# A change to a kernel

A Trainium2 kernel in raw Bass. Each change is traced through the code before it is run; then its result is given, and at the end why.

## The inputs

From the reference program:

~~~python
D_MODEL = 1024
BATCH = 1
SEQ = 1024
DEPTH = 1
DEC_BATCH = 8
DEC_SEQ = 16
PAST_LEN = 1024
CHUNK = 64
Q_BLOCK = 128
HGRN_DK = 128
HGRN_DV = 128
HGRN_HEADS = D_MODEL // HGRN_DK
DIFF_DH = 64
DIFF_HEADS = D_MODEL // (2 * DIFF_DH)
DIFF_SCALE = DIFF_DH ** -0.5
MEM_LEN = 256
MEM_HEADS = 4
MEM_DH = D_MODEL // MEM_HEADS
REL_BUCKETS = 32
REL_MAX_DIST = 128
D_FF = 256 * ((8 * D_MODEL // 3 + 255) // 256)
FFN_CONV = 3
N_BRANCH = 3
BRANCH_W = D_MODEL
RMS_EPS = 1e-6
IN_WIDTHS = (HGRN_HEADS * HGRN_DK, HGRN_HEADS * HGRN_DK, HGRN_HEADS * HGRN_DV, HGRN_HEADS * HGRN_DV,
             DIFF_HEADS * 2 * DIFF_DH, DIFF_HEADS * 2 * DIFF_DH, DIFF_HEADS * 2 * DIFF_DH,
             MEM_HEADS * MEM_DH, N_BRANCH * D_MODEL)
IN_COLS = sum(IN_WIDTHS)
kernel_name = "hybrid_stream_hgrn2_diffattn_step"
_drawn_inputs = setup_inputs
def setup_inputs(seed: int = 0) -> dict:
    key = jax.random.key(seed)
    ks = jax.random.split(key, 32)
    def nrm(k, shape, scale):
        return scale * jax.random.normal(k, shape, jnp.float32)
    return {
        "x_prompt": nrm(ks[0], (BATCH, SEQ, D_MODEL), 1.0),
        "x_sample": nrm(ks[1], (DEC_BATCH, DEC_SEQ, D_MODEL), 1.0),
        "mem_prompt": nrm(ks[2], (BATCH, MEM_LEN, D_MODEL), 1.0),
        "cache_diff_k": nrm(ks[3], (DEPTH, DEC_BATCH, DIFF_HEADS, PAST_LEN, 2 * DIFF_DH), 1.0),
        "cache_diff_v": nrm(ks[4], (DEPTH, DEC_BATCH, DIFF_HEADS, PAST_LEN, 2 * DIFF_DH), 1.0),
        "cache_mem_k": nrm(ks[5], (DEPTH, DEC_BATCH, MEM_HEADS, MEM_LEN, MEM_DH), 1.0),
        "cache_mem_v": nrm(ks[6], (DEPTH, DEC_BATCH, MEM_HEADS, MEM_LEN, MEM_DH), 1.0),
        "state_hgrn": nrm(ks[7], (DEPTH, DEC_BATCH, HGRN_HEADS, HGRN_DK, HGRN_DV), 0.5),
        "state_ffn_conv": nrm(ks[8], (DEPTH, DEC_BATCH, FFN_CONV - 1, 2 * D_FF), 1.0),
        "rel_bias": nrm(ks[9], (REL_BUCKETS, DIFF_HEADS), 0.5),
        "hgrn_lb_logits": nrm(ks[10], (DEPTH + 1, HGRN_HEADS * HGRN_DK), 1.0),
        "norm_attn": 1.0 + nrm(ks[11], (DEPTH, D_MODEL), 0.05),
        "w_in": nrm(ks[12], (DEPTH, D_MODEL, IN_COLS), D_MODEL ** -0.5),
        "hgrn_onorm": 1.0 + nrm(ks[13], (DEPTH, HGRN_DV), 0.05),
        "diff_lambda": nrm(ks[14], (DEPTH, 4, DIFF_DH), 0.1),
        "diff_subln": 1.0 + nrm(ks[15], (DEPTH, 2 * DIFF_DH), 0.05),
        "mem_norm": 1.0 + nrm(ks[16], (DEPTH, D_MODEL), 0.05),
        "w_mem_kv": nrm(ks[17], (DEPTH, D_MODEL, 2 * MEM_HEADS * MEM_DH), D_MODEL ** -0.5),
        "w_branch": nrm(ks[18], (DEPTH, N_BRANCH, BRANCH_W, D_MODEL), BRANCH_W ** -0.5),
        "w_out": nrm(ks[19], (DEPTH, D_MODEL, D_MODEL), D_MODEL ** -0.5),
        "norm_ffn": 1.0 + nrm(ks[20], (DEPTH, D_MODEL), 0.05),
        "w_up": nrm(ks[21], (DEPTH, D_MODEL, 2 * D_FF), D_MODEL ** -0.5),
        "conv_w": nrm(ks[22], (DEPTH, FFN_CONV, 2 * D_FF), FFN_CONV ** -0.5),
        "conv_b": nrm(ks[23], (DEPTH, 2 * D_FF), 0.02),
        "w_down": nrm(ks[24], (DEPTH, D_FF, D_MODEL), D_FF ** -0.5),
        "norm_final": 1.0 + nrm(ks[25], (D_MODEL,), 0.05),
    }
def setup_inputs(seed=0):
    import zlib
    import numpy as np
    out = dict(_drawn_inputs(seed))
    spreads = {}
    factors = {'hgrn_onorm': 3.449, 'conv_b': 4.292, 'diff_subln': 3.769, 'cache_mem_k': 2.784}
    for name, (base, spread) in spreads.items():
        noise = np.random.default_rng([zlib.crc32(name.encode()), seed]).standard_normal(out[name].shape)
        drawn = base * np.exp(spread * noise) if base else spread * noise
        out[name] = jnp.asarray(drawn.astype(out[name].dtype))
    for name, factor in factors.items():
        out[name] = (out[name] * factor).astype(out[name].dtype)
    return out
~~~

## The kernel

This version passes the check below. Parts that the changes do not touch are left out, as marked.

~~~python
import math
from contextlib import ExitStack
import concourse.bass as bass
from concourse import mybir
F32 = mybir.dt.float32
F32R = mybir.dt.float32r
U32 = mybir.dt.uint32
ALU = mybir.AluOpType
ACT = mybir.ActivationFunctionType
AX = mybir.AxisListType
ds = bass.ds
P = 128
D = 1024
KT = D // P
SEQ, DEC_B, DEC_S, PAST = 1024, 8, 16, 1024
ROWS = SEQ + DEC_B * DEC_S
NT = ROWS // P
PT = SEQ // P
NC, CW = 3, ROWS // 3
TPC = CW // P
HEADS, DH = 8, 64
# ... lines 22 to 27 left out
BUCKETS = 32
NEG = -1e30
LAMBDA_INIT = 0.8 - 0.6 * math.exp(0.0)
NREL = 384
W_HQ, W_HF, W_HI, W_HG, W_DQ, W_DK, W_DV, W_MQ, W_GL = (8 * n for n in range(9))
def tiles(ap):
    return ap.rearrange("p (c n) -> p c n", c=NC)
class Count:
    def __init__(self, eng, sem):
        self.eng, self.sem, self.base, self.k, self.i, self.per = eng, sem, 0, 0, 0, 0
# ... lines 38 to 45 left out
    def done(self, ins):
        self.k += 1
        ins.then_inc(self.sem, 1)
        self.eng.wait_ge(self.sem, self.i * self.per + (self.base + self.k))
class Program:
    def __init__(self, nc, ins, outs, consts, scratch):
        self.nc, self.x, self.o, self.c, self.s = nc, ins, outs, consts, scratch
        self.ctx = ExitStack()
        self.w = 0
        self.r = 0
    def sb(self, name, shape, dt=F32, ctx=None):
        return (ctx or self.ctx).enter_context(self.nc.sbuf_tensor(name, shape, dt))
    def sem(self, name):
        return self.ctx.enter_context(self.nc.semaphore(name))
    def setup(self):
# ... lines 61 to 64 left out
        self.ident = self.sb("ident", [P, P])
# ... lines 66 to 68 left out
        self.psum = [self.ctx.enter_context(nc.psum_tensor(f"group{g}", [P, 4, 512], F32)) for g in range(2)]
        self.w_dma = [self.sem("weight_landed0"), self.sem("weight_landed1")]
        self.w_hi, self.w_lo = self.sem("weight_hi_ready"), self.sem("weight_lo_ready")
# ... lines 72 to 77 stand in the diff
        n = self.w + j
        if n >= 2:
            sp.wait_ge(self.w_lo, i * per + (n - 1))
        sp.dma_start(self.wst[:, n % 2, :], view).then_inc(self.w_dma[n % 2], 16)
    def round_w(self, act, j, i=0, per=0):
        n = self.w + j
        act.wait_ge(self.w_dma[n % 2], i * (8 * per) + 16 * (n // 2 + 1))
        act.activation(self.whi[:, n % 2, :], self.wst[:, n % 2, :], ACT.Copy).then_inc(self.w_hi, 1)
    def rest_w(self, pool, j, i=0, per=0):
        n = self.w + j
        pool.wait_ge(self.w_hi, i * per + (n + 1))
        pool.tensor_tensor(self.wlo[:, n % 2, :], self.wst[:, n % 2, :], self.whi[:, n % 2, :].bitcast(F32),
                           ALU.subtract).then_inc(self.w_lo, 1)
    def w_parts(self, pe, j, i=0, per=0):
        n = self.w + j
        pe.wait_ge(self.w_lo, i * per + (n + 1))
        v = [t[:, n % 2, :].rearrange("p (k n) -> p k n", n=P) for t in (self.whi, self.wlo)]
        return v[0], v[1]
    def take(self, pe, k, i=0, per=0):
        r = self.r + k
        pe.wait_ge(self.free[r % 2], i * (per // 2) + (r // 2 + 1))
        return self.psum[r % 2]
    def ready(self, eng, k, i=0, per=0):
        r = self.r + k
        eng.wait_ge(self.full, i * per + (r + 1))
        return self.psum[r % 2]
    def freed(self, ins, k):
        ins.then_inc(self.free[(self.r + k) % 2], 1)
    def gemm_t(self, pe, out, w, x, width=ROWS):
        (wh, wl), (xh, xl) = w, x
        n = width // NC if width == ROWS else width
        for k in range(KT):
            for c in range(width // n):
                cols = slice(c * n, (c + 1) * n)
                o = out[:, c, 0:n]
                pe.matmul(o, wh[:, k, :], xh[:, k, cols], start=(k == 0), stop=False)
                pe.matmul(o, wh[:, k, :], xl[:, k, cols], start=False, stop=False)
                last = pe.matmul(o, wl[:, k, :], xh[:, k, cols], start=False, stop=(k == KT - 1))
        return last
    def next_product(self, pe, j, k):
        self.gemm_t(pe, self.take(pe, k), self.w_parts(pe, j), (self.hhi, self.hlo)).then_inc(self.full, 1)
    def gemm_piece(self, pe, out, w, x, c):
        (wh, wl), (xh, xl) = w, x
        cols = slice(c * CW, (c + 1) * CW)
        for k in range(KT):
            pe.matmul(out, wh[:, k, :], xh[:, k, cols], start=(k == 0), stop=False)
            pe.matmul(out, wh[:, k, :], xl[:, k, cols], start=False, stop=False)
            last = pe.matmul(out, wl[:, k, :], xh[:, k, cols], start=False, stop=(k == KT - 1))
        return last
# ... lines 127 to 141 left out
    def w_in(self, block, i=0, per=0):
        w = self.x["w_in"][0].rearrange("(k p) n -> p k n", p=P)
        return w[:, :, ds(i * (per * P) + block * P, P)] if per else w[:, :, block * P:(block + 1) * P]
def columns(ap):
# ... lines 146 to 154 stand in the diff
    rs = g.sb("x_rstd", [P, NT], ctx=ctx)
# ... lines 156 to 221 stand in the diff
            dve.memset(g.eps[:], EPS).then_inc(base_s, 1)
# ... lines 223 to 229 stand in the diff
                dve.tensor_tensor(lbl[:, n, :], lbl[:, n, :], lbm[:], ALU.subtract).then_inc(lb_sub, 1)
            dve.wait_ge(lb_exp, 1)
            g.dve.done(dve.tensor_tensor(lbm[:], lbl[:, 0, :], lbl[:, 1, :], ALU.add))
            g.dve.done(dve.reciprocal(lbm[:], lbm[:]))
# ... lines 234 to 293 stand in the diff
    def __init__(self, g, names):
        self.g, self.k, self.n, self.base = g, {n: k for k, n in enumerate(names)}, len(names), g.r
        assert len(self.k) == len(names)
    def full_value(self, n, i, ahead=0):
        return i * self.n + (self.base + self.k[n] + 1 + ahead * self.n)
    def take(self, pe, n, i=0):
        r = self.base + self.k[n]
        pe.wait_ge(self.g.free[r % 2], i * (self.n // 2) + (r // 2 + 1))
        return self.g.psum[r % 2]
    def ready(self, eng, n, i=0, ahead=0):
        eng.wait_ge(self.g.full, self.full_value(n, i, ahead))
        return self.g.psum[(self.base + self.k[n]) % 2]
    def freed(self, ins, n):
        ins.then_inc(self.g.free[(self.base + self.k[n]) % 2], 1)
    def freed_value(self, n, i=0, back=0):
        r = self.base + self.k[n]
        return self.g.free[r % 2], i * (self.n // 2) + (r // 2 + 2 - back * (self.n // 2))
    def wait_freed(self, eng, n, i=0, back=0):
        eng.wait_ge(*self.freed_value(n, i, back))
def flat(ap):
# ... lines 314 to 321 stand in the diff
        ("key", "log_decay", "decay0", "decay1", "mixed0", "mixed1", "query_decayed",
         "key_decayed", "key_rows", "value_rows", "scores", "silu_gate", "out_squares", "out", "gate0", "gate1"))
    fg, qq = g.first_q, g.first_k
# ... lines 325 to 334 left out
    consts_in, cb = g.consts, g.cb
    s0_in, out_st, out_ns, out_y = (
        g.sem(n) for n in ("sample_states_in", "states_out", "sample_states_out", "y0_out"))
# ... lines 338 to 348 stand in the diff
    bs = [t.rearrange("p (h g) n -> p h g n", g=2) for t in (ns[:], st[:, 1:])]
    toep = sq[:, 0:P].rearrange("p (h n) -> p h n", h=HEADS)
    chid, shid = sq[:, P:3 * P], sq[:, 3 * P:5 * P].rearrange("p (g n) -> p g n", g=2)
# ... lines 352 to 359 stand in the diff
    riders = dict(zip(("DIAG", "L0", "L1", "VT", "L2", "KD", "L3", "L4", "L5", "L6"),
# ... lines 361 to 371 left out
    with nc.Block() as block:
        @block.sync
# ... lines 374 to 384 stand in the diff
                rows = slice(m * DEC_S, (m + 1) * DEC_S)
                sp.dma_start(bn[rows, :, :], shifted[0:DEC_S, :, 0:P]).then_inc(near_in, 16)
                sp.dma_start(toep[rows, :, :], shifted[0:DEC_S, :, P:P + DEC_S]).then_inc(near_in, 16)
            sp.dma_start(keep[:], g.c["scan_keep"]).then_inc(consts_in, 16)
            sp.dma_start(masks[:], g.c["level_masks"]).then_inc(consts_in, 16)
# ... lines 390 to 420 left out
            for n in range(2):
# ... lines 422 to 425 left out
                for k in range(2):
                    sp.dma_start(tabs[4 * k:4 * k + 4, :, at + P:at + 2 * P].rearrange("h p n -> p h n"),
                                 bs[k][:, :, n, :]).then_inc(tables_out, 16)
            with sp.Fori(0, HEADS - 1) as i:
                head(i, *(g.w_in(n + 1, i, 1) for n in (W_HF, W_HQ, W_HI, W_HG)))
            head(HEADS - 1, g.w_in(W_DQ), g.w_in(W_DK), g.w_in(W_DV), g.w_in(W_DQ + 1), last=True)
            for stored in (out_y, out_st, out_ns, *out_gt):
# ... lines 433 to 451 stand in the diff
            def head(i, last=False):
                def rider(n):
                    dst, src = rider_out(n)
                    return act.activation(dst, src, ACT.Copy)
# ... lines 456 to 485 left out
                    R.freed(act.activation(tiles(fg[:]), ps[:, 0:NC, 0:CW], ACT.Copy, scale=DH ** -0.5), "F")
                    g.round_w(act, W_Q, i, NW)
                else:
                    R.freed(act.activation(tiles(fg[:]), ps[:, 0:NC, 0:CW], ACT.Sigmoid), "F")
# ... lines 490 to 507 left out
                R.freed(act.activation(tiles(qq[:]), ps[:, 0:NC, 0:CW], ACT.Copy), "Q")
# ... lines 509 to 513 left out
                act.activation(sq[:], sq[:], ACT.Exp, scale=-0.5).then_inc(rt_r, 1)
            with act.Fori(0, HEADS - 1) as i:
                head(i)
# ... lines 517 to 542 stand in the diff
                    dve.wait_ge(xl_r, i * LEVELS + (ahead * LEVELS + l - 1))
# ... lines 544 to 547 left out
            def decays(i, ahead):
                lb, lb1, lb1n = (t[:, ds(i + ahead, 1)] for t in (g.lb, g.lb1, g.lb1n))
                h = ahead + 1
                if ahead:
                    R.wait_freed(dve, "F", i)
# ... lines 553 to 559 stand in the diff
                dve.wait_ge(logf_r, i + h)
                dve.tensor_tensor_scan(bb[:], keep[:], fg[:], 0.0, ALU.mult, ALU.add).then_inc(b_r, 1)
# ... lines 562 to 570 left out
            def scores(n, m, nt, i, ahead=0):
# ... lines 572 to 589 left out
                R.freed(dve.tensor_copy(dst, src), n)
            def opening(i, ahead):
                if ahead:
# ... lines 593 to 599 stand in the diff
                difference(3, i, ahead)
                scores("DIAG", 0, NT, i, ahead)
            def head(i, last=False):
# ... lines 603 to 632 left out
                dve.wait_ge(rt_r, i + 1)
                dve.scalar_tensor_tensor(ob[:], ob[:], onorm[:], sq[:], ALU.mult, ALU.mult).then_inc(y1_r, 1)
                dve.wait_ge(y1_r, i + 1)
                dve.wait_ge(gs_r, i + 1)
# ... lines 637 to 642 stand in the diff
        @block.gpsimd
        def _(pool):
            pool.wait_ge(consts_in, cb + 96)
# ... lines 646 to 685 left out
        def _(pe):
            def head(i):
                def take(n):
                    ps = R.take(pe, n, i)
                    if n in riders:
                        p, c = riders[n]
                        w = g.w_parts(pe, p, i, NW)
                        return ps, g.gemm_piece(pe, ps[:, 3, 0:CW], w, (g.hhi, g.hlo), c)
                    return ps, None
# ... lines 695 to 756 left out
                product("Q", W_Q)
                ps, _ = take("MS")
                pe.wait_ge(sq_r, i + 1)
# ... lines 760 to 769 stand in the diff
            g.next_product(pe, 2 + HEADS * NW, HEADS * R.n)
    g.r += HEADS * R.n
    g.cb += 96
    g.w += HEADS * NW
    ctx.close()
def diff_phase(g):
    nc = g.nc
    ctx = ExitStack()
    vr, ot, sq, gt, qn, kn, vt = (g.sb(n, [P, ROWS], ctx=ctx) for n in (
        "diff_v_rows", "diff_out", "diff_squares", "diff_gate", "next_q", "next_k", "next_v"))
    qq, kk = g.first_q, g.first_k
# ... lines 781 to 788 left out
    qb = g.sb("query_blocks", [P, DEC_B, 2 * DEC_S], ctx=ctx)
# ... lines 790 to 793 left out
# ... lines 794 to 800 stand in the diff
    kc_in, vc_in = [g.sem(f"cached_k{n}_in") for n in range(len(kbuf))], [g.sem(f"cached_v{n}_in") for n in range(2)]
# ... lines 802 to 805 left out
    (over_r, nm_r, w_r, sq_r, rs_r, y_r, gt_r) = (g.sem(n) for n in (
        "next_head_copied", "row_max_ready", "weights_ready", "diff_squares_ready",
        "diff_rstd_ready", "y1_ready", "diff_gate_ready"))
    NQ = PT
    NW = 4
    first = 3
    before = Results(g, ["V"])
    g.r += before.n
    R = Results(g, ["S0", "VT", "S1", "KR", "S2", "T0", "S3", "T1", "S4", "T2", "S5", "T3", "S6", "T4", "S7", "T5",
# ... lines 815 to 824 stand in the diff
# ... lines 825 to 828 left out
    with nc.Block() as block:
# ... lines 830 to 909 left out
        def _(act):
# ... lines 911 to 918 left out
            def head(i, lead=False, last=False):
                def result(n):
                    return R.ready(act, n, i)
                def rider_out(piece):
# ... lines 923 to 925 left out
                    buf, scale = ((qn, DH ** -0.5), (kn, 1.0), (vt, 1.0), (gt, 1.0))[p]
                    if piece == 2 * NC:
                        act.wait_ge(out_k, i * 32 + 64)
# ... lines 929 to 937 stand in the diff
# ... lines 938 to 1000 left out
                act.activation(sq[:, SEQ:], ot[:, SEQ:], ACT.Square).then_inc(sq_r, 1)
# ... lines 1002 to 1008 stand in the diff
# ... lines 1009 to 1012 left out
# ... lines 1013 to 1025 stand in the diff
            g.dve.done(dve.tensor_scalar(cf[:, 0, 0:1], mrow[:, 0:1], 1.0, None, ALU.mult))
            dve.tensor_reduce(lsum, dl[:, :, 0, :], AX.X, ALU.add).then_inc(lam_r, 1)
            dve.wait_ge(lexp_r, 1)
# ... lines 1029 to 1106 left out
        def _(pool):
# ... lines 1108 to 1119 left out
            def hand_over_samples(i):
                pool.sem_inc(pool_turn, 1)
                copy(kk[:, SEQ:], kn[:, SEQ:], i, 3)
# ... lines 1123 to 1129 stand in the diff
            with pool.Fori(0, HEADS - 1) as i:
# ... lines 1131 to 1137 stand in the diff
                hand_over_samples(i + 1)
                g.rest_w(pool, first + 5, i, NW)
            g.rest_w(pool, first + 2, HEADS - 1, NW)
        @block.tensor
        def _(pe):
            def head(i, last=False):
                def take(n):
                    return R.take(pe, n, i)
                def ride(a, b):
                    for step in range(a, b):
                        piece, at = divmod(step, STEPS)
                        p, c = divmod(piece, NC)
                        if not rides(piece, last):
                            continue
# ... lines 1152 to 1164 stand in the diff
                    for a in range(0, keys(t), 512):
# ... lines 1166 to 1266 left out
def mem_phase(g):
    nc = g.nc
    ctx = ExitStack()
    MT = MEM // P
    mq, yc = (g.sb(n, [P, 2, ROWS], ctx=ctx) for n in ("mem_q", "mem_out"))
    mk, mkr, mvr, ps_s, pt_s, qp = (g.sb(n, [P, 2, 256], ctx=ctx) for n in (
        "mem_kt", "mem_k_rows", "mem_v_rows", "sample_probs", "sample_probs_t", "mem_query_blocks"))
# ... lines 1274 to 1276 left out
    mx, sm, ms, ss = (g.sb(n, [P, PT], ctx=ctx) for n in ("mem_row_max", "mem_row_sum", "mem_sample_max",
                                                         "mem_sample_sum"))
    gcol = g.sb("mem_norm_col", [P, KT], ctx=ctx)
    rows, tmp = pr[:].rearrange("p (t a) n -> p t (a n)", t=MT), flat(pt[:]).rearrange("p (k n) -> p k n", k=KT)
# ... lines 1281 to 1289 stand in the diff
    NW = 6
    first = 2
    W_K, W_V, W_Q = (first, first + 1), (first + 2, first + 3), (first + 4, first + 5)
    pre = Results(g, ["Q0", "N", "Q1"])
# ... lines 1294 to 1302 left out
    with nc.Block() as block:
# ... lines 1304 to 1343 left out
        def _(act):
# ... lines 1345 to 1347 left out
            act.wait_ge(consts_in, cb + 32)
            for t in range(MT):
# ... lines 1350 to 1356 stand in the diff
            pre.freed(act.activation(tiles(mq[:, 1, :]), ps[:, 0:NC, 0:CW], ACT.Copy, scale=MD ** -0.5), "Q1")
            g.round_w(act, W_K[1])
# ... lines 1359 to 1428 left out
            for stored in (out_y, out_mk, out_mv):
# ... lines 1430 to 1436 stand in the diff
            dve.wait_ge(root_r, 1)
            g.dve.done(dve.reciprocal(mx[:, 0:MT], mx[:, 0:MT]))
            for t in range(MT):
                dve.tensor_scalar(rows[:, t, :], rows[:, t, :], mx[:, t:t + 1], None, ALU.mult).then_inc(scaled, 1)
            ps = pre.ready(dve, "N")
            for t in range(MT):
                cols = slice(t * P, (t + 1) * P)
# ... lines 1444 to 1512 left out
                def take(n):
                    ps = R.take(pe, n, r)
                    if n in riders and not last:
                        return ps, query(ps, 3, *riders[n])
                    return ps, None
# ... lines 1518 to 1613 left out
def up_product(pe, ps, w, ahi, alo, free, arriving=None):
# ... lines 1615 to 1626 left out
    ctx = ExitStack()
# ... lines 1628 to 1630 left out
    gcol = g.sb("norm_ffn_col", [P, KT], ctx=ctx)
    xc = yst[:, 0:2].rearrange("p c (t n) -> p c t n", n=P)
    sq, rs, acc = yst[:, 2:4], yst[:, 6], yst[:, 7]
    tmp = [yst[:, k] for k in (4, 5, 0, 1)]
# ... lines 1635 to 1645 left out
    consts_in, cb = g.consts, g.cb
    mhi_r, mlo_r, sq_r, zero_r, acc_r, rs_r, h_tmp, h_hi = (g.sem(n) for n in (
        "merged_hi", "merged_lo", "x2_squares_ready", "sum_zeroed", "squares_summed", "x2_rstd_ready",
        "h2_full_ready", "h2_hi"))
    h_lo = [g.sem("h2_lo_even"), g.sem("h2_lo_odd")]
# ... lines 1651 to 1677 left out
            def load_x(i, c):
                cols = ds(i * (2 * P) + c * P, P)
                sp.dma_start(xc[:, c, 0:PT, :], g.x["x_prompt"][0].rearrange("(t p) d -> p t d", p=P)[:, :, cols])\
                    .then_inc(x_in[c], 16)
                sp.dma_start(xc[:, c, PT, :], g.x["x_sample"].rearrange("b s d -> (b s) d")[:, cols])\
                    .then_inc(x_in[c], 16)
# ... lines 1684 to 1906 left out
    def wait(self, eng, sem, per, k, back=0):
# ... lines 1908 to 1910 left out
def ffn_phase(g, ahi, alo, xt, vec):
    nc = g.nc
    ctx = ExitStack()
# ... lines 1914 to 1916 left out
    EXT = S0 + DEC_B * SW
# ... lines 1918 to 1924 left out
    cb = [g.sb(n, [P, EXT], ctx=ctx) for n in ("conv_gate", "conv_value")]
# ... lines 1926 to 1929 left out
    zero_r, pad_r, c0_r, c1_r, c2_r, silu_r, a_r, hi_r, lo_r, new_r, dhi_r, dlo_r = (
        g.sem(n) for n in (
            "up_zeroed", "pads_ready", "tap0_done", "tap1_done", "tap2_done", "ffn_silu_ready",
            "ffn_product_ready", "ffn_hi_ready", "ffn_lo_ready", "new_conv_ready", "down_hi_ready", "down_lo_ready"))
# ... lines 1934 to 1946 left out
    ss, rs = (g.sb(n, [P, NT], ctx=ctx) for n in ("x3_sum", "x3_rstd"))
    rows = [t[:, 0:D] for t in (*ext, *cb)]
    grow = g.wst[:, 0, :]
    consts_in, base = g.consts, g.cb
    sq_r, rs_r = g.sem("x3_squares_ready"), g.sem("x3_rstd_ready")
# ... lines 1952 to 2290 left out
    hot = (np.arange(BUCKETS)[:, None] == bucket[None, :]).astype(np.float32)
# ... lines 2292 to 2315 left out
def kernel(**inputs):
# ... lines 2317 to 2320 left out
    arrays, ins, consts = {}, {}, {}
    for group, given in ((ins, inputs), (consts, shape_constants())):
        for name, value in given.items():
            a = np.ascontiguousarray(value)
            arrays[f"in_{name}"] = a
            group[name] = nc.dram_tensor(f"in_{name}", a.shape, mybir.dt.from_np(a.dtype), kind="ExternalInput").ap()
# ... lines 2327 to 2331 left out
~~~

## The check

Each version is built for the chip and then run in the instruction-level simulator with its race detector on. The run must end, and the outputs must be finite and agree with the reference within bounds. A version can fail by a data race, a semaphore race, a deadlock, NaN or inf, wrong values, a read of memory that it has not written, or a refusal by the build. The simulator fills memory that was never written with NaN and refuses most reads of bytes that still belong to an earlier tile.

## Change 1, to the kernel above

~~~diff
--- before.py
+++ after.py
@@ -72,6 +72,7 @@
         self.full = self.sem("result_full")
         self.free = [self.sem("group0_free"), self.sem("group1_free")]
         self.consts, self.cb = self.sem("constants_in"), 0
+        self.zeroed = self.sem("buffers_zeroed")
         self.dve = Count(nc.vector, self.sem("dve_chain"))
         self.pool = Count(nc.gpsimd, self.sem("pool_chain"))
     def load_w(self, sp, view, j, i=0, per=0):
@@ -146,9 +147,10 @@
     return ap.rearrange("(k p) -> p k", p=P)
 def norm_phase(g):
     nc = g.nc
+    g.first = ExitStack()
+    g.first_q, g.first_k = (g.sb(n, [P, ROWS], ctx=g.first) for n in ("diff_q", "diff_k"))
     ctx = ExitStack()
-    NX = 4
-    xr = g.sb("x_rows", [P, NX, D], ctx=ctx)
+    xr = g.sb("x_rows", [P, NT, D], ctx=ctx)
     sq = g.sb("x_squares", [P, D], ctx=ctx)
     tmp = g.sb("h_full", [P, 2, KT, P], ctx=ctx)
     ss = g.sb("x_sum", [P, NT], ctx=ctx)
@@ -156,66 +158,88 @@
     gcol = g.sb("norm_attn_col", [P, KT], ctx=ctx)
     lbl = g.sb("lb_logits", [P, 2, KT], ctx=ctx)
     lbm = g.sb("lb_max", [P, KT], ctx=ctx)
-    landed = [g.sem(f"x_landed{n}") for n in range(NX)]
+    landed = [g.sem(f"x_landed{n}") for n in range(4)]
     consts_in, cb = g.consts, g.cb
-    summed, rstd, scaled, h_hi, h_lo, lb_sub, lb_exp = (
-        g.sem(n) for n in ("x_summed", "x_rstd_ready", "x_scaled", "h_hi", "h_lo", "lb_shifted",
+    summed, rstd, scaled, h_hi, lb_sub, lb_exp = (
+        g.sem(n) for n in ("x_summed", "x_rstd_ready", "x_scaled", "h_hi", "lb_shifted",
                            "lb_exp"))
-    base_s = g.sem("base_constants")
+    base_s, lb_in = g.sem("base_constants"), g.sem("lb_logits_in")
     table, spread, hot, brow = (g.sb(n, s, ctx=ctx) for n, s in (
         ("bias_table", [BUCKETS, HEADS]), ("bias_table_spread", [BUCKETS, HEADS, P]), ("bucket_hot", [BUCKETS, NREL]),
         ("bias_rows", [P, HEADS, NREL])))
     bias_in, brow_full, brow_r = (g.sem(n) for n in ("bias_table_in", "bias_row_full", "bias_row_ready"))
     g.brow_out = g.sem("bias_row_out")
+    h_lo = [g.sem("h_lo_even"), g.sem("h_lo_odd")]
+    g.piece_full, g.piece_out = g.sem("piece_full"), g.sem("piece_out")
+    g.piece_bank = [g.psum[n][:, 3, 0:CW] for n in range(2)]
+    pieces = [(p, c) for c in range(NC) for p in range(2)]
+    def bias_bank(h):
+        return g.psum[(g.r + h + 1) % 2][:, 2, 0:NREL]
     def x_rows(t):
         return g.x["x_prompt"][0, t * P:(t + 1) * P, :] if t < PT else \
             g.x["x_sample"].rearrange("b s d -> (b s) d")
     with nc.Block() as block:
         @block.sync
         def _(sp):
-            sp.dma_start(xr[:, 0, :], x_rows(0)).then_inc(landed[0], 16)
+            def load_x(t):
+                if t >= 4:
+                    sp.wait_ge(summed, t - 3)
+                sp.dma_start(xr[:, t, :], x_rows(t)).then_inc(landed[t % 4], 16)
+            load_x(0)
             sp.dma_start(g.ident[:], g.c["ident"]).then_inc(consts_in, 16)
+            load_x(1)
             with nc.allow_non_contiguous_dma(reason="columns of 1024 values"):
                 sp.dma_start(gcol[:], columns(g.x["norm_attn"][0])).then_inc(consts_in, 16)
-                for n in range(2):
-                    sp.dma_start(lbl[:, n, :], columns(g.x["hgrn_lb_logits"][n])).then_inc(consts_in, 16)
+            load_x(2)
+            g.load_w(sp, g.w_in(W_HF), 0)
+            load_x(3)
             sp.dma_start(table[:], g.x["rel_bias"]).then_inc(bias_in, 16)
             sp.dma_start(hot[:], g.c["bucket_hot"]).then_inc(bias_in, 16)
-            for t in range(1, NT):
-                if t >= NX:
-                    sp.wait_ge(g.full, g.r + t - NX + 1)
-                sp.dma_start(xr[:, t % NX, :], x_rows(t)).then_inc(landed[t % NX], 16)
-                if t == NX - 1:
-                    g.load_w(sp, g.w_in(W_HF), 0)
-                    g.load_w(sp, g.w_in(W_HQ), 1)
+            g.load_w(sp, g.w_in(W_HQ), 1)
+            for t in range(4, NT):
+                load_x(t)
+            with nc.allow_non_contiguous_dma(reason="columns of 1024 values"):
+                for n in range(2):
+                    sp.dma_start(lbl[:, n, :], columns(g.x["hgrn_lb_logits"][n])).then_inc(lb_in, 16)
         @block.scalar
         def _(act):
             act.wait_ge(base_s, 3)
-            act.wait_ge(lb_sub, 3)
-            act.activation(lbl[:], lbl[:], ACT.Exp).then_inc(lb_exp, 1)
             def squares(t):
-                act.wait_ge(landed[t % NX], 16 * (t // NX + 1))
+                act.wait_ge(landed[t % 4], 16 * (t // 4 + 1))
                 if t:
                     act.wait_ge(summed, t)
-                act.activation(sq[:], xr[:, t % NX, :], ACT.Square, accum_out=ss[:, t:t + 1]).then_inc(summed, 1)
+                act.activation(sq[:], xr[:, t, :], ACT.Square, accum_out=ss[:, t:t + 1]).then_inc(summed, 1)
+            def bias_row(h):
+                act.wait_ge(brow_full, h + 1)
+                act.activation(brow[:, h, :], bias_bank(h), ACT.Copy).then_inc(brow_r, 1)
+            def piece_out(k):
+                p, c = pieces[k]
+                act.wait_ge(g.piece_full, k + 1)
+                act.activation((g.first_q, g.first_k)[p][:, c * CW:(c + 1) * CW], g.piece_bank[p],
+                               (ACT.Sigmoid, ACT.Copy)[p]).then_inc(g.piece_out, 1)
             squares(0)
             squares(1)
             for t in range(NT):
                 if t + 2 < NT:
                     squares(t + 2)
                 if t in (0, 1):
-                    act.wait_ge(brow_full, t + 1)
-                    for n in range(2):
-                        h = 4 * t + 2 * n
-                        act.activation(brow[:, h:h + 2, :], g.psum[n][:, 2:4, 0:NREL], ACT.Copy).then_inc(brow_r, 1)
-                if t == 1:
-                    act.wait_ge(brow_r, 4)
-                    act.dma_start(g.s["bias_row"].rearrange("h p n -> p h n"), brow[:]).then_inc(g.brow_out, 16)
-                if t == 3:
-                    g.round_w(act, 0)
-                    g.round_w(act, 1)
+                    g.round_w(act, t)
+                if t >= 3:
+                    bias_row(t - 3)
+                if t == 7:
+                    piece_out(0)
                 act.wait_ge(g.free[(g.r + t) % 2], (g.r + t) // 2 + 2)
                 act.activation(g.hhi[:, :, t * P:(t + 1) * P], tmp[:, t % 2], ACT.Copy).then_inc(h_hi, 1)
+            bias_row(HEADS - 2)
+            piece_out(1)
+            bias_row(HEADS - 1)
+            act.wait_ge(brow_r, HEADS)
+            act.dma_start(g.s["bias_row"].rearrange("h p n -> p h n"), brow[:]).then_inc(g.brow_out, 16)
+            act.wait_ge(lb_sub, 3)
+            act.activation(lbl[:], lbl[:], ACT.Exp).then_inc(lb_exp, 1)
+            piece_out(2)
+            piece_out(3)
+            piece_out(4)
         @block.vector
         def _(dve):
             dve.memset(g.ones[:], 1.0 / P).then_inc(base_s, 1)
@@ -223,7 +247,29 @@
             dve.memset(g.mhalf[:], -0.5).then_inc(base_s, 1)
             dve.sem_inc(g.free[0], 1)
             dve.sem_inc(g.free[1], 1)
-            dve.wait_ge(consts_in, cb + 64)
+            dve.wait_ge(consts_in, cb + 32)
+            def scale(t):
+                v = rs[:, t:t + 1]
+                dve.wait_ge(rstd, t + 1)
+                dve.tensor_scalar(xr[:, t, :], xr[:, t, :], v, None, ALU.mult).then_inc(scaled, 1)
+            def rest(t):
+                dve.wait_ge(h_hi, t + 1)
+                cols = slice(t * P, (t + 1) * P)
+                dve.tensor_tensor(g.hlo[:, :, cols], tmp[:, 0], g.hhi[:, :, cols].bitcast(F32), ALU.subtract)\
+                    .then_inc(h_lo[0], 1)
+            scale(0)
+            for t in range(NT):
+                if t + 1 < NT:
+                    scale(t + 1)
+                if t >= 2:
+                    dve.wait_ge(h_lo[t % 2], t // 2)
+                ps = g.ready(dve, t)
+                g.freed(dve.tensor_tensor(tmp[:, t % 2], ps[:, 0:2, :].rearrange("p c (k n) -> p (c k) n", n=P),
+                                          gcol[:].unsqueeze(2).to_broadcast([P, KT, P]), ALU.mult), t)
+                if t % 2:
+                    rest(t - 1)
+            rest(NT - 1)
+            dve.wait_ge(lb_in, 32)
             dve.tensor_tensor(lbm[:], lbl[:, 0, :], lbl[:, 1, :], ALU.max).then_inc(lb_sub, 1)
             dve.wait_ge(lb_sub, 1)
             for n in range(2):
@@ -234,60 +280,63 @@
             g.dve.done(dve.tensor_tensor(g.lb[:], lbl[:, 0, :], lbm[:], ALU.mult))
             g.dve.done(dve.tensor_tensor(g.lb1[:], lbl[:, 1, :], lbm[:], ALU.mult))
             g.dve.done(dve.tensor_scalar(g.lb1n[:], g.lb1[:], -1.0, None, ALU.mult))
-            def scale(t):
-                v = rs[:, t:t + 1]
-                dve.wait_ge(rstd, t + 1)
-                dve.tensor_scalar(xr[:, t % NX, :], xr[:, t % NX, :], v, None, ALU.mult).then_inc(scaled, 1)
-            def rest(t):
-                dve.wait_ge(h_hi, t + 1)
-                cols = slice(t * P, (t + 1) * P)
-                dve.tensor_tensor(g.hlo[:, :, cols], tmp[:, t % 2], g.hhi[:, :, cols].bitcast(F32), ALU.subtract)\
-                    .then_inc(h_lo, 1)
-            scale(0)
-            for t in range(NT):
-                if t + 1 < NT:
-                    scale(t + 1)
-                if t >= 2:
-                    dve.wait_ge(h_lo, t - 1)
-                ps = g.ready(dve, t)
-                g.freed(dve.tensor_tensor(tmp[:, t % 2], ps[:, 0:2, :].rearrange("p c (k n) -> p (c k) n", n=P),
-                                          gcol[:].unsqueeze(2).to_broadcast([P, KT, P]), ALU.mult), t)
-                if t:
-                    rest(t - 1)
-            rest(NT - 1)
         @block.gpsimd
         def _(pool):
+            def rest(t):
+                pool.wait_ge(h_hi, t + 1)
+                cols = slice(t * P, (t + 1) * P)
+                pool.tensor_tensor(g.hlo[:, :, cols], tmp[:, 1], g.hhi[:, :, cols].bitcast(F32), ALU.subtract)\
+                    .then_inc(h_lo[1], 1)
             pool.wait_ge(base_s, 3)
-            pool.wait_ge(bias_in, 32)
-            pool.tensor_scalar(spread[:], table[:].unsqueeze(2).to_broadcast([BUCKETS, HEADS, P]), 1.0, None, ALU.mult)\
-                .then_inc(base_s, 1)
             for t in range(NT):
                 pool.wait_ge(summed, t + 1)
                 v = rs[:, t:t + 1]
                 g.pool.done(pool.tensor_scalar(v, ss[:, t:t + 1], 1.0 / D, EPS, ALU.mult, ALU.add))
                 pool.tensor_tensor(v, v, g.mhalf[:], ALU.pow).then_inc(rstd, 1)
-            g.rest_w(pool, 0)
-            g.rest_w(pool, 1)
+                if t == 1:
+                    pool.wait_ge(bias_in, 32)
+                    pool.tensor_scalar(spread[:], table[:].unsqueeze(2).to_broadcast([BUCKETS, HEADS, P]), 1.0, None,
+                                       ALU.mult).then_inc(base_s, 1)
+                if t in (2, 3):
+                    g.rest_w(pool, t - 2)
+                if t in (3, 5, 7):
+                    rest(t - 2)
+            rest(NT - 2)
         @block.tensor
         def _(pe):
-            pe.wait_ge(consts_in, cb + 64)
+            def bias_row(h):
+                if h == 0:
+                    pe.wait_ge(base_s, 4)
+                if h >= 2:
+                    pe.wait_ge(brow_r, h - 1)
+                pe.matmul(bias_bank(h), spread[:, h, :], hot[:], start=True, stop=True).then_inc(brow_full, 1)
+            def piece(k):
+                p, c = pieces[k]
+                w = g.w_parts(pe, p)
+                pe.wait_ge(h_lo[0], (2, 3, 5)[c])
+                pe.wait_ge(h_lo[1], (1, 3, 4)[c])
+                if c:
+                    pe.wait_ge(g.piece_out, k - 1)
+                g.gemm_piece(pe, g.piece_bank[p], w, (g.hhi, g.hlo), c).then_inc(g.piece_full, 1)
+            pe.wait_ge(consts_in, cb + 32)
             for t in range(NT):
                 pe.wait_ge(scaled, t + 1)
                 ps = g.take(pe, t)
                 for k in range(KT):
                     last = pe.transpose(ps[:, k // 4, (k % 4) * P:(k % 4 + 1) * P],
-                                        xr[:, t % NX, k * P:(k + 1) * P], g.ident[:])
+                                        xr[:, t, k * P:(k + 1) * P], g.ident[:])
                 last.then_inc(g.full, 1)
-                if t in (0, 1):
-                    if t:
-                        pe.wait_ge(brow_r, 2)
-                    else:
-                        pe.wait_ge(base_s, 4)
-                    for n in range(4):
-                        last = pe.matmul(g.psum[n // 2][:, 2 + n % 2, 0:NREL], spread[:, 4 * t + n, :], hot[:],
-                                         start=True, stop=True)
-                    last.then_inc(brow_full, 1)
-    g.cb += 64
+                if 2 <= t:
+                    bias_row(t - 2)
+                if t == 5:
+                    piece(0)
+                if t == 7:
+                    piece(1)
+            bias_row(HEADS - 1)
+            piece(2)
+            piece(3)
+            piece(4)
+    g.cb += 32
     g.r += NT
     ctx.close()
 class Results:
@@ -314,8 +363,6 @@
     return ap.rearrange("p a n -> p (a n)")
 def hgrn_phase(g):
     nc = g.nc
-    g.first = ExitStack()
-    g.first_q, g.first_k = (g.sb(n, [P, ROWS], ctx=g.first) for n in ("diff_q", "diff_k"))
     ctx = ExitStack()
     kk, bb, d0, d1, x0, x1, qe, kd, kdr, vv, sc, gs, sq, ob, gt0, gt1 = (
         g.sb(n, [P, ROWS], ctx=ctx) for n in
@@ -338,11 +385,11 @@
     sc_turn = g.sem("scores_turn")
     out_gt = [g.sem("hgrn_gate0_out"), g.sem("hgrn_gate1_out")]
     (key_r, fg_r, logf_r, b_r, d_r, e_r, xr_r, xl_r, gs_r, gt_r, qexp_r, qe_r, dk_r, kexp_r, kd_r, vm_r, el_r, st_r,
-     ns_r, sq_r, rt_r, y1_r, y_r, ln_r, zero_r) = (g.sem(n) for n in (
+     ns_r, sq_r, rt_r, y1_r, y_r, ln_r) = (g.sem(n) for n in (
          "key_ready", "forget_ready", "log_forget", "log_decay_ready", "difference", "decay_exp", "mixed_right",
          "mixed_left", "silu_ready", "hgrn_gate_ready", "query_exp", "query_decayed_ready", "last_difference",
          "key_exp", "key_decayed_ready", "values_by_stream", "chunk_decay_ready", "states_ready",
-         "sample_states_new", "out_squares_ready", "out_rstd", "out_normed", "y0_ready", "out_log", "hgrn_zeroed"))
+         "sample_states_new", "out_squares_ready", "out_rstd", "out_normed", "y0_ready", "out_log"))
     near_in, near_r, tables_out = (g.sem(n) for n in ("bias_tables_in", "bias_tables_ready", "bias_tables_out"))
     near = [t[:, 0:D].rearrange("p (h n) -> p h n", h=4) for t in (gt0, gt1)]
     bn = vv[:, 0:D].rearrange("p (h n) -> p h n", h=HEADS)
@@ -352,8 +399,6 @@
     NEAR_IN, TABLES = 16 * (2 + 2 * (P // DEC_S)), 16 * 8
     NW = 6
     vt = kdr
-    pre = Results(g, ["F", "Q"])
-    g.r += pre.n
     R = Results(g, ["DIAG", "L0", "L1", "VT", "L2", "KD", "L3", "ST", "L4", "L5", "F", "L6", "X", "O", "Q", "MS"])
     assert R.n % 2 == 0 and R.k["Q"] == R.n - 2
     W_VT, W_GS, W_G0, W_F, W_G1, W_Q = range(2, 2 + NW)
@@ -374,11 +419,11 @@
         def _(sp):
             g.load_w(sp, g.w_in(W_HI), W_VT)
             g.load_w(sp, g.w_in(W_HG), W_GS)
+            sp.wait_ge(g.brow_out, 16)
             sp.dma_start(chid, g.c["chunk_hidden"]).then_inc(consts_in, 16)
             sp.dma_start(shid, g.c["stream_hidden"]).then_inc(consts_in, 16)
             shifted = g.s["bias_row"].rearrange("h p n -> h (p n)")[:, 127:127 + P * (NREL - 1)]\
                 .rearrange("h (p n) -> p h n", n=NREL - 1)
-            sp.wait_ge(g.brow_out, 16)
             for n in range(2):
                 sp.dma_start(near[n], shifted[:, 4 * n:4 * n + 4, 0:2 * P]).then_inc(near_in, 16)
             for m in range(P // DEC_S):
@@ -433,19 +478,17 @@
                 sp.wait_ge(stored, HEADS * 16 + 16)
         @block.scalar
         def _(act):
-            act.wait_ge(zero_r, 1)
+            act.wait_ge(g.zeroed, 1)
             def level(l, i, ahead=0):
                 v = halves(dd[l % 2][:], l)
                 act.wait_ge(d_r, i * LEVELS + (ahead * LEVELS + l + 1))
                 act.activation(v[:, :, 0, :], v[:, :, 0, :], ACT.Exp, scale=-1.0).then_inc(e_r, 1)
                 act.activation(v[:, :, 1, :], v[:, :, 1, :], ACT.Exp).then_inc(e_r, 1)
-            ps = pre.ready(act, "F")
-            pre.freed(act.activation(tiles(fg[:]), ps[:, 0:NC, 0:CW], ACT.Sigmoid), "F")
             act.wait_ge(fg_r, 1)
             act.activation(fg[:], fg[:], ACT.Ln).then_inc(logf_r, 1)
+            act.wait_ge(g.piece_full, 6)
+            act.activation(qq[:, 2 * CW:], g.piece_bank[1], ACT.Copy).then_inc(g.piece_out, 1)
             g.round_w(act, W_VT)
-            ps = pre.ready(act, "Q")
-            pre.freed(act.activation(tiles(qq[:]), ps[:, 0:NC, 0:CW], ACT.Copy), "Q")
             level(0, 0)
             level(1, 0)
             g.round_w(act, W_GS)
@@ -517,26 +560,12 @@
             head(HEADS - 1, last=True)
         @block.vector
         def _(dve):
-            dve.memset(sc[:], 0.0).then_inc(zero_r, 1)
+            dve.memset(sc[:], 0.0).then_inc(g.zeroed, 1)
             dve.memset(st[:, 0, :], 0.0).then_inc(st_r, 1)
             dve.sem_inc(y_r, 1)
             for stored in (out_y, out_st, out_ns, *out_gt):
                 dve.sem_inc(stored, 16)
             dve.wait_ge(consts_in, cb + 96)
-            dve.wait_ge(near_in, NEAR_IN)
-            for n in range(2):
-                g.dve.done(dve.tensor_tensor(near[n], near[n], chid.unsqueeze(1).to_broadcast([P, 4, 2 * P]), ALU.add))
-            for n in range(2):
-                for k in range(2):
-                    ins = dve.tensor_tensor(
-                        bs[k][:, :, n, :].rearrange("p h (b s) -> p h b s", s=DEC_S),
-                        toep[:, 4 * k:4 * k + 4, :].unsqueeze(2).to_broadcast([P, 4, DEC_B, DEC_S]),
-                        shid[:, n, :].rearrange("p (b s) -> p b s", s=DEC_S).unsqueeze(1)
-                        .to_broadcast([P, 4, DEC_B, DEC_S]), ALU.add)
-                    if (n, k) == (1, 1):
-                        ins.then_inc(near_r, 1)
-                    else:
-                        g.dve.done(ins)
             def difference(l, i, ahead=0):
                 if l >= 2:
                     dve.wait_ge(xr_r, i * LEVELS + (ahead * LEVELS + l - 1))
@@ -553,7 +582,7 @@
                     dve.wait_ge(xl_r, i * LEVELS + LEVELS)
                     dve.wait_ge(xr_r, i * LEVELS + LEVELS)
                 else:
-                    pre.wait_freed(dve, "F")
+                    dve.wait_ge(g.piece_out, 5)
                 dve.tensor_scalar(kk[:], fg[:], lb1n, lb1, ALU.mult, ALU.add).then_inc(key_r, 1)
                 dve.wait_ge(key_r, i + h)
                 dve.tensor_scalar(fg[:], fg[:], lb1, lb, ALU.mult, ALU.add).then_inc(fg_r, 1)
@@ -593,7 +622,7 @@
                     R.wait_freed(dve, "Q", i)
                     dve.wait_ge(g.full, R.full_value("L6", i))
                 else:
-                    pre.wait_freed(dve, "Q")
+                    dve.wait_ge(g.piece_out, 6)
                 right(0, i, ahead)
                 difference(2, i, ahead)
                 right(1, i, ahead)
@@ -637,6 +666,20 @@
                 dve.tensor_tensor(ob[:], ob[:], gs[:], ALU.mult).then_inc(y_r, 1)
             decays(0, 0)
             opening(0, 0)
+            dve.wait_ge(near_in, NEAR_IN)
+            for n in range(2):
+                g.dve.done(dve.tensor_tensor(near[n], near[n], chid.unsqueeze(1).to_broadcast([P, 4, 2 * P]), ALU.add))
+            for n in range(2):
+                for k in range(2):
+                    ins = dve.tensor_tensor(
+                        bs[k][:, :, n, :].rearrange("p h (b s) -> p h b s", s=DEC_S),
+                        toep[:, 4 * k:4 * k + 4, :].unsqueeze(2).to_broadcast([P, 4, DEC_B, DEC_S]),
+                        shid[:, n, :].rearrange("p (b s) -> p b s", s=DEC_S).unsqueeze(1)
+                        .to_broadcast([P, 4, DEC_B, DEC_S]), ALU.add)
+                    if (n, k) == (1, 1):
+                        ins.then_inc(near_r, 1)
+                    else:
+                        g.dve.done(ins)
             with dve.Fori(0, HEADS - 1) as i:
                 head(i)
             head(HEADS - 1, last=True)
@@ -760,10 +803,10 @@
                 for c in range(NC):
                     last = pe.matmul(ps[:, c, 0:CW], g.ones[:], sq[:, c * CW:(c + 1) * CW], start=True, stop=True)
                 last.then_inc(g.full, 1)
-            for n, j in (("F", 0), ("Q", 1)):
-                w = g.w_parts(pe, j)
-                g.gemm_t(pe, pre.take(pe, n), w, (g.hhi, g.hlo)).then_inc(g.full, 1)
-            pre.wait_freed(pe, "Q")
+            w = g.w_parts(pe, 1)
+            pe.wait_ge(g.piece_out, 4)
+            g.gemm_piece(pe, g.piece_bank[1], w, (g.hhi, g.hlo), 2).then_inc(g.piece_full, 1)
+            pe.wait_ge(g.piece_out, 6)
             with pe.Fori(0, HEADS - 1) as i:
                 head(i)
             head(HEADS - 1)
@@ -794,7 +837,7 @@
     dl = wt[:, 1, 0:4 * DH].rearrange("p (a b n) -> p a b n", a=2, b=2)
     lsum, mrow = nm[:, 0, :], nm[:, 1, :]
     consts_in, cb = g.consts, g.cb
-    lam_r, lexp_r, zero_r, pool_turn = (g.sem(n) for n in ("lambda_products", "lambda_exp", "diff_zeroed", "pool_turn"))
+    lam_r, lexp_r, pool_turn = (g.sem(n) for n in ("lambda_products", "lambda_exp", "pool_turn"))
     kslot = ((3, 0), (0, 0), (1, 0), (2, 0), (0, 1), (1, 1), (2, 1), (0, 2))
     kbuf = [flat(kc[:, 0]), flat(kc[:, 1]), flat(kc[:, 2]), gt[:, 0:PAST]]
     kuses = [sum(n == slot for n, _ in kslot) for slot in range(len(kbuf))]
@@ -815,10 +858,9 @@
                     "T6", "T7", "T8", "SL0", "PT0", "OS0", "SL1", "OC0", "PT1", "OS1", "OC1", "MS"])
     assert R.n % 2 == 0
     STEPS, PIECES = 3 * KT, 4 * NC
-    rider_full, rider_free = g.sem("rider_full"), g.sem("rider_free")
     rider_bank = g.psum[(R.base + 1) % 2][:, 3, 0:CW]
     def rider(piece, i, last):
-        return i * PIECES + (piece - 3 * NC if last else piece)
+        return i * PIECES + (2 * NC + (piece - 3 * NC if last else piece))
     def rides(piece, last):
         return not (last and piece < 3 * NC)
     def keys(t):
@@ -929,9 +971,9 @@
                     elif piece == 3 * NC:
                         act.wait_ge(out_gt, i * 16 + 16)
                         act.wait_ge(kt_r, i * DEC_B + 1)
-                    act.wait_ge(rider_full, rider(piece, i, last) + 1)
+                    act.wait_ge(g.piece_full, rider(piece, i, last) + 1)
                     act.activation(buf[:, c * CW:(c + 1) * CW], rider_bank, ACT.Copy, scale=scale)\
-                        .then_inc(rider_free, 1)
+                        .then_inc(g.piece_out, 1)
                 def probs(t):
                     ps = result(f"S{t}").rearrange("p (m a) n -> p m (a n)", m=2)
                     act.wait_ge(nm_r, i * 10 + (t + 1))
@@ -1002,7 +1044,7 @@
                 rider_out(NQ + 3)
                 ps = result("MS")
                 R.freed(act.activation(tiles(sq[:]), ps[:, 0:NC, 0:CW], ACT.Ln, bias=g.eps[:]), "MS")
-                act.wait_ge(rider_free, rider(PIECES, i, last) + 1)
+                act.wait_ge(g.piece_out, rider(PIECES, i, last))
                 act.activation(gt[:], gt[:], ACT.Sigmoid).then_inc(gt_r, 1)
                 if last:
                     g.round_w(act, first + 2, i, NW)
@@ -1013,13 +1055,12 @@
             rstd(HEADS - 1, 0)
         @block.vector
         def _(dve):
-            dve.memset(qb[:], 0.0).then_inc(zero_r, 1)
+            dve.memset(qb[:], 0.0).then_inc(g.zeroed, 1)
             dve.sem_inc(out_y, 16)
             dve.sem_inc(out_gt, 16)
             dve.sem_inc(out_v, 32)
             dve.sem_inc(out_k, 32)
             dve.sem_inc(y_r, 1)
-            dve.sem_inc(rider_free, 1)
             dve.wait_ge(consts_in, cb + 64)
             g.dve.done(dve.tensor_tensor(dl[:, :, 0, :], dl[:, :, 0, :], dl[:, :, 1, :], ALU.mult))
             g.dve.done(dve.tensor_scalar(sgn[:], mrow[:, 1:2], 1.0, None, ALU.mult))
@@ -1123,7 +1164,7 @@
                 for m in range(2):
                     query_block(qn, i, m)
             pool.sem_inc(over_r, 3)
-            pool.wait_ge(zero_r, 1)
+            pool.wait_ge(g.zeroed, 2)
             for m in range(2):
                 query_block(qq, 0, m)
             g.rest_w(pool, 4)
@@ -1131,7 +1172,7 @@
                 g.rest_w(pool, first + 2, i, NW)
                 g.rest_w(pool, first + 3, i, NW)
                 pool.wait_ge(g.full, R.full_value("S7", i))
-                pool.wait_ge(rider_free, rider(2 * NC, i, False) + 1)
+                pool.wait_ge(g.piece_out, rider(2 * NC, i, False))
                 hand_over_prompt(i + 1)
                 g.rest_w(pool, first + 4, i, NW)
                 pool.wait_ge(g.full, R.full_value("SL1", i))
@@ -1152,13 +1193,13 @@
                         if at == 0 or step == a:
                             wh, wl = g.w_parts(pe, first + (0 if last else p), i, NW)
                         if at == 0:
-                            pe.wait_ge(rider_free, rider(piece, i, last) + 1)
+                            pe.wait_ge(g.piece_out, rider(piece, i, last))
                         k, part = divmod(at, 3)
                         w, x = ((wh, g.hhi), (wh, g.hlo), (wl, g.hhi))[part]
                         ins = pe.matmul(rider_bank, w[:, k, :], x[:, k, c * CW:(c + 1) * CW],
                                         start=(at == 0), stop=(at == STEPS - 1))
                         if at == STEPS - 1:
-                            ins.then_inc(rider_full, 1)
+                            ins.then_inc(g.piece_full, 1)
                 def scores(t):
                     ps = take(f"S{t}")
                     ps = ps.rearrange("p (m a) n -> p m a n", m=2)
@@ -1281,9 +1322,9 @@
     consts_in, cb = g.consts, g.cb
     kt_r = g.sem("cached_mem_k_turned")
     kc_in = [g.sem(f"cached_mem_k{n}_in") for n in range(2)]
-    vc_in, sq_r, root_r, scaled, mhi_r, mlo_r, zero_r, qp_r = (g.sem(n) for n in (
+    vc_in, sq_r, root_r, scaled, mhi_r, mlo_r, qp_r = (g.sem(n) for n in (
         "cached_mem_v_in", "mem_squares", "mem_root", "mem_scaled",
-        "mem_hi_ready", "mem_lo_ready", "mem_zeroed", "mem_query_blocks_ready"))
+        "mem_hi_ready", "mem_lo_ready", "mem_query_blocks_ready"))
     shift_r, probs_r, s_shift_r, s_probs_r, out_mk, out_mv, out_y = (g.sem(n) for n in (
         "mem_shifted", "mem_probs_ready", "mem_sample_shifted", "mem_sample_probs_ready", "mem_k_out", "mem_v_out",
         "y2_out"))
@@ -1350,7 +1391,7 @@
                 act.activation(yc[:, t, 0:D], rows[:, t, :], ACT.Square, accum_out=sm[:, t:t + 1]).then_inc(sq_r, 1)
             act.wait_ge(sq_r, MT)
             act.activation(mx[:, 0:MT], sm[:, 0:MT], ACT.Sqrt, bias=g.eps[:], scale=1.0 / D).then_inc(root_r, 1)
-            act.wait_ge(zero_r, 1)
+            act.wait_ge(g.zeroed, 3)
             pre.wait_freed(act, "N")
             act.activation(mhi[:], tmp, ACT.Copy).then_inc(mhi_r, 1)
             ps = pre.ready(act, "Q1")
@@ -1430,7 +1471,7 @@
                 act.wait_ge(stored, MH * 16 + 16)
         @block.vector
         def _(dve):
-            dve.memset(qp[:], 0.0).then_inc(zero_r, 1)
+            dve.memset(qp[:], 0.0).then_inc(g.zeroed, 1)
             for stored in (out_y, out_mk, out_mv):
                 dve.sem_inc(stored, 16)
             dve.wait_ge(consts_in, cb + 32)
~~~

### Trace

1. Hunks in order.
 - setup: new semaphore `zeroed`.
 - norm allocation: `first_q`/`first_k` move here, ahead of `ctx`; `xr` grows from 4 to 9 tiles; new `lb_in`, a pair `h_lo[0..1]`, `piece_full`/`piece_out`, `piece_bank` (bank 3 of each group), and bias rows in bank 2.
 - norm sync: loads reordered; tile t>=4 waits `summed`, not `full`.
 - norm scalar: bias rows one per trip, weights rounded at t=0,1, five `piece_out`.
 - norm vector: even `rest` only; lb work goes last.
 - norm gpsimd: odd `rest`, `rest_w` inside the loop.
 - norm tensor: bias rows and five pieces; `cb` += 32.
 - hgrn: `pre` removed; sixth piece; `brow_out` wait earlier; near-table adds after `opening(0, 0)`.
 - diff: `rider_full`/`rider_free` replaced by `piece_full`/`piece_out`, offset 2*NC.
 - diff and mem: `zero_r` becomes `zeroed` at 2 and 3.

2. Loads. `landed[t % 4]` is shared by tiles t and t-4. Load 4 waits `summed` >= 1 and load 8 waits `summed` >= 5. Square t-4 is counted only after its own wait on `landed` passed, so one DMA per semaphore is in flight. Each tile has its own slot, so no load overwrites a tile.

3. `tmp` and the `h_lo` pair. Vector writes `tmp[:, t % 2]` at t=2 after `h_lo[0]` >= 1, which is rest(0), issued in trip 1. At t=3 it needs `h_lo[1]` >= 1, which is gpsimd rest(1). At t=8 it needs `h_lo[0]` >= 4, which is rest(6), issued in trip 7. Even rests are 0,2,4,6,8 (five); odd are 1,3,5,7 (four). Each rest reads the right half, `tmp[:, 0]` or `tmp[:, 1]`, and waits `h_hi` >= t+1.

4. Can gpsimd hold up the chain? At t=3 it produces rstd 4, then `rest_w(1)`, then rest(1), which needs `h_hi` >= 2. Scalar gives that in trip 1 after `round_w(1)`, whose load waits on nothing. Vector trip 3 calls scale(4), which needs rstd 5 and so rest(1); tile 1 was put in `tmp` in vector trip 1. At t=7, rest(5) needs `h_hi` 6, from vector trip 5; vector trip 7 needs rstd 9 after it. Every edge points to an earlier tile, so there is no cycle.

5. Bias rows. Tensor runs row t-2 in trip t, and row h waits `brow_r` >= h-1, the read of row h-2 from the same bank. Row 6 in trip 8 needs row 4, copied by scalar in trip 7 before `piece_out(0)`. Row 7 needs row 5, copied in scalar trip 8. Scalar's row 6 needs tensor trip 8, and row 7 comes before `piece(2)`. The outgoing DMA waits for all eight. Transposes fill banks 0 and 1, bias bank 2, pieces bank 3; the Trainium skill states that collisions go by bank and quadrant, so these three do not meet.

6. Pieces. CW = 384 is three tiles. c=0 needs even 0,2 and odd 1: (2,1). c=1 needs tiles through 5: (3,3). c=2 needs all: (5,4). The code has exactly those. Piece k>=2 waits `piece_out` >= k-1, so piece k-2 is out of the same bank. Scalar's `piece_out(0)` in trip 7 waits for piece 0 from tensor trip 5. `piece_out(2)` waits behind the lb exponent, which needs vector's tail, which needs only `h_hi` 9 and `lb_in` 32; scalar has already issued tile 8. Tensor's piece 4 can wait for that without blocking anybody. Sigmoid goes to `first_q` (W_HF) and Copy to `first_k` (W_HQ), as the removed `pre` code had it.

7. Sixth piece. Does dropping `pre.ready` let `round_w(act, W_VT)` overwrite `whi` slot 0 while tensor still reads it? Scalar first waits `piece_full` >= 6, so all reads of slots 0 and 1 are finished. Gpsimd's `wlo` write follows `w_hi`. `decays` waits `piece_out` 5, which covers all of `fg`; `opening` waits 6, which covers `qq`. Scalar waits `fg_r` before piece 5 leaves, and vector's `fg` needs only five outs: no cycle. Tensor then waits 6 before the DIAG rider reuses bank 3.

8. Result counts. `g.r` after norm is 9, formerly 11 with `pre`; the parity is equal. DIAG is result 9: group 1, `free[1]` >= 5, and 1+4 increments exist. Result 10 needs `free[0]` >= 6, and 1+5 exist. `consts_in` now has two DMAs in norm (ident and gcol), matching `cb` += 32; the lb columns use `lb_in`.

9. The bias-row DMA is issued late and is asynchronous, so `brow` may still be being read when hgrn starts. Where does it lie? From the start of norm's `ctx`: `xr` 36864, `sq` 4096, `tmp` 8192, small columns about 230, `spread` 4096, `hot` 1536, so `brow` covers about 55 to 67.3 thousand bytes, if allocation stacks in order. In hgrn `sq` (index 12 at 4608 each) starts at 55296, so `chid` would land on it. The moved `sp.wait_ge(g.brow_out, 16)` precedes that DMA. The memset of `sc` is at 46080 to 50688, below `brow`; `st` is named outside the sixteen buffers, and its allocation is left out. Should it follow those sixteen it starts past 73728. Vector and gpsimd then wait `cb + 96`, whose printed DMAs follow that wait. Scalar's first writes go to `fg` and `qq`, outside this region. This also shows the new lifetime of `first_q` is legal: it sits below both contexts.

10. The moved near adds. They read `gt0`/`gt1` and `sq`, and write `ns` and `st[:, 1:]`; `vv` holds `bn` for a table DMA. Can another engine now overwrite these earlier? The squares in `sq` follow O, which by the listed order needs scores vector produces in `head`, after the adds. Writers of `gt0`, `vv` and `st` in head 0 are in left-out lines. The constants `NEAR_IN, TABLES` and `tables_out` suggest waits for stored tables, which would include these adds, but the deciding lines are not printed. Printed parts of decays and opening touch `fg`, `kk`, `bb`, the mixed and difference buffers and `sc`, none of them shared. For a hang: `near_r` now follows DIAG, whose rider would use W_VT, loaded before the `brow_out` wait. Sync's constants must precede any wait on `near_r`, because vector waited for 96 ahead of the adds before too. No printed line closes a cycle.

11. Diff riders. Six pieces are out on entry. Piece 0 of head 0 waits `piece_out` >= 6 and scalar waits `piece_full` >= 7. Head 7, last, piece 9: 84+6+0 = 90, against 6+7*12 = 90 outs. `rider(PIECES, 7, True)` = 93 = 90+3. Gpsimd's wait at head 0 is 12, six riders out. The old extra 1 went with the removed `sem_inc`, and every printed +1 on the free side is gone, while the full side keeps it.

12. `zeroed`: vector adds one each in hgrn, diff and mem, and the waits are 1, 2, 3. One incrementer in order gives no ambiguity.

13. Space and operands: norm holds 73728 for hi/lo h, 24576 weights, 9216 first buffers, about 67300 context, near 175 thousand plus small items, under roughly 208 KiB. Gpsimd's new subtract has only SBUF operands, and it already does the same kind into `wlo`.

14. Weighing: no fault follows from printed lines. The riskiest access is the `chid` write over `brow`, closed by the moved `brow_out` wait; next are the moved near adds, which depend partly on unprinted waits. The forecast is a pass, with a race around those adds as the remaining risk.

Verdict before the run: it passes the check (chance of passing: 85 in 100).

### Result

The version passed the check. It also gave the right result on a Trainium2 chip.

## Why change 1 passed

A near version failed with a semaphore race:

~~~text
SemaphoreRace: SP (I-62) increments semaphore 111:x_landed0 from 16 to 32 and is not ordered after Activation (I-73)'s wait for it >= 16, which can be met by SP (I-52) (incremented it to 16) and also by this update: on hardware the wait may pass after either.
~~~

From that version to this one:

~~~diff
--- before.py
+++ after.py
@@ -183,4 +183,6 @@
         def _(sp):
             def load_x(t):
+                if t >= 4:
+                    sp.wait_ge(summed, t - 3)
                 sp.dma_start(xr[:, t, :], x_rows(t)).then_inc(landed[t % 4], 16)
             load_x(0)
~~~

The near version breaks at the reuse of four `landed` semaphores by nine x tiles. With `xr` grown to `NT` slots, no load overwrites another tile, so the old wait on `g.full` looks unnecessary. It also ordered the semaphore, though: it held load t until tile t-4 had been transposed, hence after its square had passed `landed`.

The near version lacks only `if t >= 4:` / `sp.wait_ge(summed, t - 3)`. Its message fits load 4: `x_landed0` goes from 16 to 32 while Activation's wait for `>= 16`, that of `squares(0)`, can be met by either increment. Here load 4 waits for `summed` 1 and load 8 for 5. Square t-4 raises `summed` to t-3 only after its own `act.wait_ge(landed[t % 4], 16 * (t // 4 + 1))`, so one load per semaphore is in flight.

The deciding rule stands behind the message: an increment that could also meet an earlier wait must be ordered after that wait or after the increments that the wait counts. Load 4 in the near version is ordered after neither. The Trainium skill's page on DMA gives the chip side: two DMAs in flight on one semaphore can fill each other's count before the data has landed. The chip run shows this version correct; the near version on the chip is not run.

The trace in hindsight. Step 2 decided it: `summed` 1 for load 4 and 5 for load 8, recounted, order each new increment after the earlier wait. These counts recount as well: five even and four odd rests, `free[1]` at 5, `free[0]` at 6, rider value 90 for head 7. Step 9 assumes stacked allocation and a place for `st` that is not printed. Step 10 lists `gt0`/`gt1` only as read, while the first two adds also write them in place through `near[n]`; that is an omission and does not change its conclusion. It rests on left-out lines of head 0 and the sync queue; the result settles that doubt about the moved near-table adds, and that no hang closes through `near_r`.

To carry over. When a change gives each DMA its own buffer and drops a wait, check whether that wait also kept two DMAs that share a completion semaphore apart, and find the line that orders the later load after the earlier load's waiter or after the earlier load's completion.
